# A change to a kernel

A Trainium2 kernel in Tile. Each change is traced through the code before it is run; then its result is given, and at the end why.

## The inputs

From the reference program:

~~~python
D_MODEL = 1024
BATCH = 1
SEQ = 256
DEPTH = 2
GRID_W = 64
CTX_LEN = 256
EPS = 1e-6
N_DIR = 2
D_CONV = D_MODEL // 4
D_MLSTM = D_MODEL // 2
D_LRU = D_MODEL // 4
D_MIX = D_CONV + D_MLSTM + D_LRU
CONV_WIDTH = 31
MLSTM_HEADS = 4
MLSTM_HD = D_MLSTM // MLSTM_HEADS
MLSTM_CHUNK = 128
LRU_HEADS = 4
LRU_BW = D_LRU // LRU_HEADS
LRU_CONV_WIDTH = 4
LRU_C = 8.0
SPLITS = (D_CONV, D_CONV, D_MLSTM, D_MLSTM, D_MLSTM, D_MLSTM,
          N_DIR * MLSTM_HEADS, N_DIR * MLSTM_HEADS, D_LRU, D_LRU)
IN_COLS = sum(SPLITS)
N_GROUPS = 4
EXPERTS_PER_GROUP = 4
N_EXPERTS = N_GROUPS * EXPERTS_PER_GROUP
TOP_K = 2
D_EXPERT = 512
kernel_name = 'hybrid_conv_mlstm_rglru_hmoe_dit'
~~~

The reference program's inputs, by name, type and shape:

~~~text
x: float32 [1, 256, 1024]
c: float32 [1, 1024]
ctx: float32 [1, 256, 1024]
c_ctx: float32 [1024]
w_mod: float32 [2, 1024, 6144]
b_mod: float32 [2, 6144]
norm1_g: float32 [2, 1024]
norm2_g: float32 [2, 1024]
w_in: float32 [2, 1024, 3088]
conv_w: float32 [2, 31, 256]
conv_b: float32 [2, 256]
conv_ln_g: float32 [2, 256]
conv_ln_b: float32 [2, 256]
mlstm_b_i: float32 [2, 2, 4]
mlstm_b_f: float32 [2, 2, 4]
mlstm_norm_g: float32 [2, 512]
lru_conv_w: float32 [2, 2, 4, 256]
lru_conv_b: float32 [2, 2, 256]
lru_w_a: float32 [2, 2, 4, 64, 64]
lru_b_a: float32 [2, 2, 256]
lru_w_x: float32 [2, 2, 4, 64, 64]
lru_b_x: float32 [2, 2, 256]
lru_lambda: float32 [2, 2, 256]
w_out: float32 [2, 1024, 1024]
w_rg: float32 [2, 1024, 4]
b_rg: float32 [2, 4]
w_re: float32 [2, 1024, 16]
b_re: float32 [2, 16]
w_gate: float32 [2, 16, 1024, 512]
w_up: float32 [2, 16, 1024, 512]
w_down: float32 [2, 16, 512, 1024]
final_g: float32 [1024]
~~~

## The kernel

This version passes the check below. Parts that the changes do not touch are left out, as marked.

~~~python
from contextlib import ExitStack
import concourse.bass as bass
import concourse.tile as tile
from concourse import mybir
from concourse._compat import with_exitstack
F32 = mybir.dt.float32
F32R = mybir.dt.float32r
I32 = mybir.dt.int32
AF = mybir.ActivationFunctionType
OP = mybir.AluOpType
AX = mybir.AxisListType
P = 128
D = 1024
KC = 8
NE = 16
EPS = 1e-6
BIG = 1e30
DH = 128
NTAP = 31
C_IDENT, C_MB0, C_MB1, C_TRI0, C_TRI1, C_STRICT, C_IOTA = [128 * i for i in range(7)]
C_MISC = 128 * 7
NCONST = C_MISC + 32
RING = 7
OVER = 3
NPE = 1
BP = (2, 3)
ENGS = [mybir.EngineType.PE, mybir.EngineType.Activation, mybir.EngineType.DVE]
RING2 = (2, 4)
START = {mybir.EngineType.Activation, mybir.EngineType.DVE, mybir.EngineType.Pool, mybir.EngineType.SP}
LOE = ((0, 1), (0, 1), (0, 1), (0, 1))
ORDER = [4 * g + j for j in range(4) for g in (0, 2, 1, 3)]
@with_exitstack
def hybrid_kernel(ctx, tc, x, c, cx, c_ctx, w_mod, b_mod, norm1_g, norm2_g, w_in, conv_w, conv_b, conv_ln_g,
# ... lines 34 to 37 left out
    V, S, G, T = nc.vector, nc.scalar, nc.gpsimd, nc.tensor
    keep = ctx.enter_context(tc.tile_pool(name="keep", bufs=1))
    ring = ctx.enter_context(tc.tile_pool(name="ring", bufs=RING))
    dram = ctx.enter_context(tc.tile_pool(name="dram", bufs=1, space=bass.MemoryType.DRAM))
    box = {}
    def show(name, ap):
        if dbg is not None and name in dbg:
            nc.sync.dma_start(dbg[name], ap)
    Yd = dram.tile([NE - NPE, P, D], F32, name="Yd", tag="Yd")
    cnt = [0]
    def bank(shape=(P, 512)):
        cnt[0] += 1
        return box["ps"].tile(list(shape), F32, tag="ps", name=f"ps{cnt[0]}", bufs=box["nps"])
    def kt(shape, dt=F32, name=None, tag=None, bufs=1):
        return keep.tile(list(shape), dt, name=name, tag=tag or name, bufs=bufs)
    blob = kt([P, NCONST], name="blob")
    nc.sync.dma_start(blob[:, 0:P], consts[:, 0:P])
    ident = blob[:, C_IDENT:C_IDENT + P]
# ... lines 56 to 64 left out
    def halves(a):
        return a[0].rearrange("(i p) d -> p i d", p=P)
    def hload(a, name, tag, pool=None):
        t = (pool or keep).tile([P, 2, D], F32, name=name, tag=tag, bufs=1)
        nc.sync.dma_start(t, halves(a))
        return t
    def pair(tag, name, dt=F32):
        return [kt([P, 4, 512], dt, name=f"{name}{h}", tag=f"{tag}{h}") for h in "ab"]
# ... lines 73 to 75 left out
    def rows(a, s, **kw):
        return a.rearrange(s, **kw)
# ... lines 78 to 90 left out
    rts = []
    def load_rows(gi, eng):
        rt = box["rows"][:, gi]
        o = 0
        for name, ap in groups[gi]:
            n = ap.shape[0]
            eng.dma_start(rt[o:o + n, :], ap)
            col[name] = (gi, o, n)
            o += n
        rts.append((rt, o))
    def columns(gi):
        rt, o = rts[gi]
        pc = kt([P, o], name=f"pc{gi}")
        ps = bank()
        T.transpose(ps[:, :o], rt[:o, :], ident[:o, :o])
        V.tensor_copy(pc, ps[:, :o])
        for name, _ in groups[gi]:
            _, o0, n = col[name]
            col[name] = pc[:, o0:o0 + n]
    cS = kt([P, KC, 32], name="cS")
    V.memset(cS, 0.0)
    cwh = kt([P, 2 * NTAP * 2], name="cwh")
# ... lines 113 to 115 left out
    def first_columns():
        columns(0)
        S.activation(cS[:, :, 0], col["c"], AF.Silu)
        S.activation(cS[:, :, 1], col["cc"], AF.Silu)
    def other_columns():
        for gi in (2, 3):
            columns(gi)
        V.tensor_scalar(cwh, col["cw"], 0.5, None, op0=OP.mult)
        for name, t in halfs.items():
            V.tensor_scalar(t, col[name], 0.5, None, op0=OP.mult)
        lam = col["lam"]
        lsp = kt([P, 8], name="lsp")
        lt = kt([P, 8], name="lt")
        V.tensor_scalar(lt, lam, -1.0, 0.0, op0=OP.mult, op1=OP.max)
        V.scalar_tensor_tensor(lsp, lam, -1.0, lam, op0=OP.mult, op1=OP.min)
        S.activation(lsp, lsp, AF.Exp)
        S.activation(lsp, lsp, AF.Ln, bias=onec)
        V.tensor_tensor(lsp, lsp, lt, op=OP.add)
        V.tensor_scalar(scol, lsp, -4.0, None, op0=OP.mult)
        V.tensor_scalar(snh, lsp, 2.0, None, op0=OP.mult)
    bif, brt = [], []
    def load_biases():
        for l in range(2):
            t = kt([P, 16], name=f"bif{l}")
            nc.gpsimd.dma_start(t[:, 0:8], mlstm_b_i[l].rearrange("d h -> (d h)").partition_broadcast(P))
            nc.gpsimd.dma_start(t[:, 8:16], mlstm_b_f[l].rearrange("d h -> (d h)").partition_broadcast(P))
            bif.append(t)
            t = kt([P, 20], name=f"brt{l}")
            nc.gpsimd.dma_start(t[:, 0:4], b_rg[l].partition_broadcast(P))
            nc.gpsimd.dma_start(t[:, 4:20], b_re[l].partition_broadcast(P))
            brt.append(t)
    modc = [kt([P, 48, 2], name=f"modc{l}") for l in range(2)]
    s1 = [kt([P, KC, 2], name=f"s1_{l}") for l in range(2)]
    s2 = [kt([P, KC, 2], name=f"s2_{l}") for l in range(2)]
    wn = [0]
    def wtile(src, shape, pool=None):
        wn[0] += 1
        t = (pool or ring).tile(list(shape), F32, tag="w", name=f"w{wn[0]}")
        nc.sync.dma_start(t, src)
        return t
    def split(eng, hi, lo, raw):
        S.copy(hi, raw)
        eng.tensor_tensor(lo, raw, hi.bitcast(F32), op=OP.subtract)
    def wpair(w, a):
        raw = wcols(w, a)
        wn[0] += 1
        return raw, *[ring.tile([P, KC, 256], F32R, tag="w", name=f"w{wn[0]}{p}") for p in "hl"]
    def whalf(raw, hi, lo, hf):
        sl = slice(4 * hf, 4 * hf + 4)
        split((V, G)[hf], hi[:, sl], lo[:, sl], raw[:, sl])
    def wsplit(w, a):
        r = wpair(w, a)
        for hf in range(2):
            whalf(*r, hf)
        return r[1:]
    def wcols(w, a, n=256):
        return wtile(w[:, a:a + n].rearrange("(k p) f -> p k f", p=P), [P, KC, n])
    def mod_ld(l, q):
        return [wcols(w_mod[l], q * 512 + hf * 256) for hf in range(2)]
    def mod_mm(l, q, tmp, ws=None):
        ps = bank()
        for hf in range(2):
            w = ws[hf] if ws else wcols(w_mod[l], q * 512 + hf * 256)
            for k in range(KC):
                j = k % 4
                T.matmul(ps[32 * j:32 * j + 32, hf * 256:hf * 256 + 256], cS[:, k, :], w[:, k, :],
                         start=(k < 4), stop=(k >= 4))
        mp = tmp.tile([P, 512], F32, tag="t2", name=f"mp{l}_{q}")
        S.copy(mp, ps)
        return mp
    def mod_fin(l, q, mp):
        ps2 = bank([P, 4, P])
        for f in range(4):
            T.transpose(ps2[:, f, :], mp[:, f * P:f * P + P], ident)
        mc = modc[l][:, 4 * q:4 * q + 4, :]
        V.tensor_reduce(mc, ps2.rearrange("p f (j m) -> p f m j", m=32)[:, :, 0:2, :], axis=AX.X, op=OP.add)
        b = col[f"bm{l}"][:, 4 * q:4 * q + 4]
        V.tensor_tensor(mc, mc, b.unsqueeze(2).to_broadcast([P, 4, 2]), op=OP.add)
    def mod_pair(l, q, tmp):
        mod_fin(l, q, mod_mm(l, q, tmp))
    def mod_scale(dst, l, ch, g, a=0, b=KC):
        for m in range(2):
            V.scalar_tensor_tensor(dst[l][:, a:b, m], modc[l][:, 8 * ch + a:8 * ch + b, m], 1.0,
                                   col[g][:, 8 * l + a:8 * l + b], op0=OP.add, op1=OP.mult)
    def gate_rows(l, ch, pool, tag, ms, bufs=1):
        g = {}
        for m in ms:
            t = pool.tile([P, D], F32, tag=tag, name=f"gr{l}_{ch}_{m}", bufs=bufs)
            for hf in range(2):
                ps = bank()
                for f in range(4):
                    k = 8 * ch + 4 * hf + f
                    T.transpose(ps[:, f * P:f * P + P], modc[l][:, k, m:m + 1].to_broadcast([P, P]), ident)
                S.copy(t[:, hf * 512:hf * 512 + 512], ps)
            g[m] = t
        return g
    def rstd_of(h, ss, junk, sq=None):
        if sq is None:
            for i in range(2):
                S.activation(junk[i], h[:, i, :], AF.Square, accum_out=ss[:, 0, i:i + 1])
        else:
            V.tensor_reduce(ss[:, 0, :], sq, axis=AX.X, op=OP.add)
        V.tensor_scalar(ss[:, 1, :], ss[:, 0, :], 1.0 / D, EPS, op0=OP.mult, op1=OP.add)
        G.tensor_tensor(ss[:, 2, :], ss[:, 1, :], mhalf[:, 0:2], op=OP.pow)
        return ss[:, 2]
    def norm_nat(h, xs, r):
        for i in range(2):
            V.tensor_scalar(xs[i], h[i], r[:, i:i + 1], None, op0=OP.mult)
        return xs
    def norm_t(xs, kp):
        ps = bank([P, 2, 2, P])
        for kk in range(2):
            k = 2 * kp + kk
            for i in range(2):
                T.transpose(ps[:, kk, i, :], xs[i][:, k * P:k * P + P], ident)
        return ps
    def norm_ev(ps, kp, m, l, sc, ch, dst, lo, c0, perm, tmp, tag="t2", eng=None):
        k2 = slice(2 * (kp % 2), 2 * (kp % 2) + 2)
        d = dst[kp // 2][:, k2, c0:c0 + 256]
        if lo is not None:
            cnt[0] += 1
            raw = tmp.tile([P, 2, 256], F32, tag, f"un{cnt[0]}")
        srcs = [ps[:, kk].rearrange("p i t -> p (i t)") for kk in range(2)]
        if perm:
            srcs = [a.rearrange("p (r w) -> p r w", r=4) for a in srcs]
        def put(eng, t, kk):
            k = 2 * kp + kk
            o = t[:, kk].rearrange("p (w r) -> p r w", r=4) if perm else t[:, kk]
            if eng is S:
                S.activation(o, srcs[kk], AF.Identity, bias=modc[l][:, 8 * ch + k, m:m + 1],
                             scale=sc[l][:, k, m:m + 1])
            else:
                V.tensor_scalar(o, srcs[kk], sc[l][:, k, m:m + 1], modc[l][:, 8 * ch + k, m:m + 1],
                                op0=OP.mult, op1=OP.add)
        if lo is None:
            put(S, d, 0)
            put(V, d, 1)
        else:
            for e, t in ((S, d), (V, raw)):
                for kk in range(2):
                    put(e, t, kk)
        if lo is not None:
            (eng or V).tensor_tensor(lo[kp // 2][:, k2, c0:c0 + 256], raw, d.bitcast(F32), op=OP.subtract)
    def norm_T(xs, m, l, sc, ch, dst, lo, c0, perm, tmp):
        for kp in range(4):
            norm_ev(norm_t(xs, kp), kp, m, l, sc, ch, dst, lo, c0, perm, tmp, eng=(V, G)[LOE[kp][m]])
    def thin0(ps, w, srcs, n, ks):
        for si, src in enumerate(srcs):
            for k in ks:
                j = k % 4
                T.matmul(ps[32 * j:32 * j + 32, :n], w[:, k, :], src[k // 4][:, k % 4, :n],
                         start=(si == 0 and k < 4), stop=(si == len(srcs) - 1 and k >= 4))
    def thin1(w, srcs, nt, tmp, name, ps=None):
        n = nt * P
        if ps is None:
            ps = bank()
            thin0(ps, w, srcs, n, range(KC))
        sb = tmp.tile([P, 512], F32, tag="t2", name=f"{name}s")
        S.copy(sb[:, :n], ps[:, :n])
        return sb
    def thin2(sb, nt):
        ps2 = bank([P, 4, P])
        for i in range(nt):
            T.transpose(ps2[:, i, :], sb[:, i * P:i * P + P], ident)
        return ps2.rearrange("p i (j m) -> p i m j", m=32)[:, 0:nt]
    def mixer(l, hs, fill):
        last = l == 1
        nseq = 1 if last else 2
        NO = 256 * nseq
        nto = 2 * nseq
        with tc.tile_pool(name=f"mx{l}", bufs=1, reuse_waits="tile") as mx, \
                tc.tile_pool(name=f"mp{l}", bufs=1, space=bass.MemoryType.PSUM, reuse_waits="tile") as mps:
            box["ps"], box["nps"] = mps, 8
            NB = {"t2": 4, "t4": 4, "q4": 6, "sm": 4}
            class tmp:
                @staticmethod
                def tile(shape, dt, tag, name, bufs=None):
                    return mx.tile(list(shape), dt, tag=tag, name=name, bufs=bufs or NB[tag])
            def t4(name, shape):
                return tmp.tile(shape, F32, "t4", f"{name}{l}")
            def q4(name, shape):
                return tmp.tile(shape, F32, "q4", f"{name}{l}")
            def t2(name, shape=(P, 512)):
                return tmp.tile(shape, F32, "t2", f"{name}{l}")
            def sm(name, shape, dt=F32, tag=None):
                return mx.tile(list(shape), dt, name=f"{name}{l}", tag=tag or name)
            def pump(n=1):
                for _ in range(n):
                    late = box.pop("late", None)
                    if fill:
                        box["late"] = fill.pop(0)(tmp)
                    if late:
                        late()
            ngh = sm("ngh", [P, 512])
            def ld_ngh():
                nc.sync.dma_start(ngh, mlstm_norm_g[l].partition_broadcast(P))
            def half_ngh():
                V.tensor_scalar(ngh, ngh, 0.5, None, op0=OP.mult)
            def thin_w():
                w = sm("w16", [P, KC, 32])
                V.memset(w, 0.0)
                nc.sync.dma_start(w[:, :, 0:16], w_in[l, :, 2560:2576].rearrange("(k p) e -> p k e", p=P))
                return w
            if l == 0:
                mn = tc.manual_schedule(engines=START)
                mn.__enter__()
                box["rows"] = sm("rows", [P, 4, P], tag="D")
                load_rows(0, nc.scalar)
                load_rows(1, nc.scalar)
                nc.gpsimd.dma_start(blob[:, P:], consts[:, P:])
                for gi in (2, 3):
                    load_rows(gi, nc.gpsimd)
                load_biases()
                warm = sm("warm", [P, 1])
                S.activation(warm, onec, AF.Silu)
                mw = {0: mod_ld(0, 0)}
                xin = [hload(x, "xl", "hl"), hload(cx, "xc", "B", mx)]
                mw[2] = mod_ld(0, 2)
                w16 = thin_w()
                wx = wpair(w_in[l], 2576)
                for q in (1, 3):
                    mw[q] = mod_ld(0, q)
                ld_ngh()
                first_columns()
                uh = pair("uT", f"uh{l}", F32R)
                ul = pair("uL", f"ul{l}", F32R)
                xs, pss = [], {}
                def into(m):
                    h = xin[m]
                    x2 = [t4(f"xs{m}{i}", [P, D]) for i in range(2)]
                    xs.append(norm_nat([h[:, i, :] for i in range(2)], x2, rstd_of(h, sm(f"ss{m}", [P, 3, 2]), x2)))
                def turn(kps):
                    for m in range(2):
                        for kp in kps:
                            pss[kp, m] = norm_t(xs[m], kp)
                def ev(kps):
                    for kp in kps:
                        for m in range(2):
                            norm_ev(pss[kp, m], kp, m, l, s1, 0, uh, ul, 256 * m, False, tmp, "q4", (V, G)[m])
                mp0 = mod_mm(0, 0, tmp, mw[0])
                columns(1)
                mod_fin(0, 0, mp0)
                into(0)
                into(1)
                turn((0, 1))
                whalf(*wx, 0)
                mp2 = mod_mm(0, 2, tmp, mw[2])
                whalf(*wx, 1)
                mod_fin(0, 2, mp2)
                mod_scale(s1, 0, 1, "n1", 0, 4)
                w0 = [wx[1:]]
                ev((0, 1))
            else:
                uh, ul = box["u"]
                w16 = thin_w()
                w0 = box["w0"]
                ld_ngh()
                half_ngh()
            def U(u, k):
                return u[k // 4][:, k % 4, :]
            def zT(w, c0, n, ps=None, ks=range(KC), js=range(3)):
                if ps is None:
                    ps = bank()
                hi, lo = w
                for j in js:
                    a, b = ((hi, uh), (lo, uh), (hi, ul))[j]
                    for k in ks:
                        T.matmul(ps[:, :n], a[:, k, c0:c0 + P], U(b, k)[:, :n], start=(j == 0 and k == 0),
                                 stop=(j == 2 and k == KC - 1))
                return ps
            def znat(ws, i):
                ps = bank()
                for hp, (hi, lo) in enumerate(ws):
                    j = 0
                    for a, b in ((hi, uh), (lo, uh), (hi, ul)):
                        for k in range(KC):
                            T.matmul(ps[:, 256 * hp:256 * hp + 256], U(b, k)[:, i * P:i * P + P], a[:, k, :],
                                     start=(j == 0), stop=(j == 3 * KC - 1))
                            j += 1
                return ps
            u32 = [[t.bitcast(F32) for t in u] for u in (uh, ul)]
            gps, zps = None, [None] * 2
            if l == 0:
                gps, zps = bank(), [bank() for _ in range(2)]
                def z_part(ks, js):
                    for ch in range(2):
                        zT(w0[0], ch * P, 512, zps[ch], ks, js)
                lo4, hi4 = range(4), range(4, KC)
                z_part(lo4, (0, 1))
                mp1 = mod_mm(0, 1, tmp, mw[1])
                turn((2, 3))
                mod_fin(0, 1, mp1)
                mp3 = mod_mm(0, 3, tmp, mw[3])
                thin0(gps, w16, u32, 512, lo4)
                mod_fin(0, 3, mp3)
                mod_scale(s1, 0, 1, "n1", 4, KC)
                ev((2, 3))
                z_part(lo4, (2,))
                other_columns()
                half_ngh()
                z_part(hi4, (0, 1))
                thin0(gps, w16, u32, 512, hi4)
                z_part(hi4, (2,))
                mn.__exit__(None, None, None)
            bd = sm("bd", [P, 2, 2, 2, P])
            V.memset(bd, 0.0)
            for wi, w in enumerate((lru_w_a, lru_w_x)):
                for e in range(2):
                    for d in range(2):
                        nc.sync.dma_start(bd[64 * e:64 * e + 64, wi, d, :, 64 * e:64 * e + 64],
                                          w[l, d].rearrange("(q e) i o -> e i q o", e=2)[e])
            AB = sm("AB", [P, 4, 64])
# ... lines 428 to 433 left out
            LT = sm("LT", [64, 4])
# ... lines 435 to 442 left out
            def gates1():
                gt["s"] = thin1(w16, u32, 4, tmp, f"g{l}", gps)
            def gates2():
                pg = thin2(gt["s"], 4)
                V.tensor_reduce(ig, pg[:, :, 0:16, :], axis=AX.X, op=OP.add)
                V.tensor_tensor(ig, ig, bif[l][:, None, :].to_broadcast([P, 4, 16]), op=OP.add)
                V.tensor_scalar(fm, ig[:, :, 8:16], 0.0, None, op0=OP.min)
                V.scalar_tensor_tensor(fe, ig[:, :, 8:16], -1.0, ig[:, :, 8:16], op0=OP.mult, op1=OP.min)
                S.activation(fe, fe, AF.Exp)
                S.activation(fe, fe, AF.Ln, bias=onec)
                for d in range(2):
                    V.tensor_tensor(Lf[:, :, 32 * d:32 * d + 4], fm[:, :, 4 * d:4 * d + 4],
                                    fe[:, :, 4 * d:4 * d + 4], op=OP.subtract)
            def gates3():
                pb = bank([P, 4, 4, 4])
                for d in range(2):
                    T.matmul(pb[:, d], tri[d], Lf[:, :, 32 * d:32 * d + 4], start=True, stop=True)
                    T.matmul(pb[:, 2 + d], ones, Lf[:, :, 32 * d:32 * d + 4], start=True, stop=True)
                for d in range(2):
                    V.tensor_copy(Bn[:, :, 4 * d:4 * d + 4], pb[:, d])
                    V.tensor_copy(Tb[:, :, 4 * d:4 * d + 4], pb[:, 2 + d])
                    V.tensor_tensor(AB[:, :, 32 * d:32 * d + 4], ig[:, :, 4 * d:4 * d + 4],
                                    Bn[:, :, 4 * d:4 * d + 4], op=OP.subtract)
                plt = bank([64, 4, 2])
                for i in range(4):
                    T.matmul(plt[:, i, :], Lf[:, i, :], ones[:, 0:2], start=True, stop=True)
                V.tensor_copy(LT, plt[:, :, 0])
            def gates4():
                AT = t2("AT", (64, 4, P))
# ... lines 472 to 475 left out
                MT = t2("MT", (64, 4, P))
# ... lines 477 to 488 left out
            def gates5():
                pmn = bank([P, 4, 64])
                for i in range(4):
                    T.transpose(pmn[:, i, :], gt["MT"][:, i, :], ident[:64, :64])
                for d in range(2):
                    V.tensor_copy(Mn[:, :, 4 * d:4 * d + 4], pmn[:, :, 32 * d:32 * d + 4])
                V.tensor_tensor(emt, Mn, Bn, op=OP.add)
                S.activation(emt, emt, AF.Exp, scale=-1.0)
# ... lines 497 to 544 left out
            else:
                qT = kt([P, 4, 512], name=f"qT{l}", tag="hl")
            kT = sm("kT", [P, 4, 512], tag="B")
            def z_x(wx):
                gates1()
                for ch in range(2):
                    ps = zps[ch] or zT(wx, ch * P, 512)
                    S.copy(xp[:, ch, :, 3:259], ps.rearrange("p (s t) -> p s t", s=2))
                    if last or ch == 0:
                        (gates2, gates3)[ch]()
                    lru_taps(ch)
            def z_conv(wv, wg, between):
                for ch in range(2):
                    pg = zT(wg, ch * P, NO)
                    tg = t2(f"tg{ch}")
                    S.activation(tg[:, :NO], pg[:, :NO], AF.Tanh, scale=0.5)
                    between[2 * ch]()
                    pv = zT(wv, ch * P, NO)
                    V.scalar_tensor_tensor(cb[:, ch, :, 15:271], tg[:, :NO].rearrange("p (s t) -> p s t", t=256), 1.0,
                                           pv[:, :NO].rearrange("p (s t) -> p s t", t=256), op0=OP.add, op1=OP.mult)
                    between[2 * ch + 1]()
            def z_qk(off, dst, n, scl, between):
                for hp in range(2):
                    w = wsplit(w_in[l], off + 256 * hp)
                    for hh in range(2):
                        ps = zT(w, hh * P, n)
                        S.activation(dst[:, 2 * hp + hh, :n], ps[:, :n], AF.Copy, scale=scl)
                        between[2 * hp + hh]()
                    pump()
            def none():
                pass
            chain = (gates4, lambda: lru_scan(0), gates5, lambda: lru_scan(1))
            if last:
                z_conv(w0[0], w0[1], (none,) * 4)
                z_x(wsplit(w_in[l], 2576))
                z_qk(512, qT, NO, DH ** -0.5, chain)
            else:
                z_x(w0[0])
                chain = (gates3, *chain)
                z_conv(wsplit(w_in[l], 0), wsplit(w_in[l], 256), chain[:4])
                z_qk(512, qT, NO, DH ** -0.5, (chain[4], none, none, none))
            z_qk(1024, kT, 512, 1.0, (none,) * 4)
            for ch in range(2):
                for j in range(NTAP):
                    wcol = cwh[:, (l * NTAP + j) * 2 + ch:(l * NTAP + j) * 2 + ch + 1]
                    src = cb[:, ch, :, j:j + 256]
# ... lines 591 to 593 left out
                    else:
                        V.scalar_tensor_tensor(acc[:, ch], src, wcol, acc[:, ch], op0=OP.mult, op1=OP.add)
            wr = kt([P, KC, 32], name=f"wr{l}", tag="wr")
            G.memset(wr, 0.0)
            nc.sync.dma_start(wr[:, :, 0:4], w_rg[l].rearrange("(k p) e -> p k e", p=P))
            nc.sync.dma_start(wr[:, :, 4:20], w_re[l].rearrange("(k p) e -> p k e", p=P))
            box["wr"] = wr
            STs = {}
            def st_tile(i):
                pS = bank([P, 4, P])
                for hd in range(4):
                    T.matmul(pS[:, hd, :], kT[:, hd, i * P:i * P + P], qT[:, hd, i * P:i * P + P],
                             start=True, stop=True)
                STs[i] = tmp.tile([P, 4, P], F32, "st", f"st{l}_{i}", 2)
                S.copy(STs[i], pS)
# ... lines 609 to 615 left out
            def chunk_a(n):
                X2_, kw2, qs2 = (q4(f"{s}{n}", [P, 2, 4, P]) if ok else None
                                 for s, ok in (("X", not last or n >= 2), ("kw", n < 3),
                                               ("qs", n > 0 and (not last or n >= 2))))
                for d in range(2):
                    i = orders[d][n]
                    outp = (i < 2) or not last
                    pM = bank([P, 4, P])
                    for hd in range(4):
                        T.transpose(pM[:, hd, :], Mn[:, i, 4 * d + hd:4 * d + hd + 1].to_broadcast([P, P]), ident)
                    e = P - 1 if d == 0 else 0
                    nx = tmp.tile([P, 16], F32, "nx", f"nx{l}_{n}_{d}", 6)
# ... lines 628 to 644 left out
                    if outp:
                        X = X2_[:, d]
# ... lines 647 to 658 left out
            def chunk_b(n):
                for d in range(2):
                    i, outp, nx, kw, X, qs = ch_[n, d]
                    Cd = Cs[d]
                    if outp:
                        dn = tmp.tile([P, 8], F32, "dn", f"dn{l}_{n}_{d}", 4)
# ... lines 665 to 705 left out
            def v_tile(i):
                ps = znat(wvs, i)
                S.copy(va[:, i, :, 0:P], ps.rearrange("p (h e) -> p h e", h=4))
# ... lines 709 to 728 left out
            def ln_in():
                for i in range(nto):
                    ps = bank([P, 2, P])
                    for ch in range(2):
                        T.transpose(ps[:, ch, :], acc[:, ch].rearrange("p s t -> p (s t)")[:, i * P:i * P + P], ident)
                    flat = ps.rearrange("p c e -> p (c e)")
                    V.bn_stats(bst[:, i, :], flat)
                    V.bn_aggr(bag[:, i, 0:2], bst[:, i, :])
                    V.tensor_scalar(bag[:, i, 2:3], bag[:, i, 1:2], EPS, None, op0=OP.add)
                    G.tensor_tensor(bag[:, i, 3:4], bag[:, i, 2:3], mhalf[:, 0:1], op=OP.pow)
                    V.tensor_scalar(xnat[:, i, :], flat, bag[:, i, 0:1], bag[:, i, 3:4], op0=OP.subtract, op1=OP.mult)
            def unperm(t, *src):
                if last:
                    return (t.rearrange("p (r w) -> p w r", r=4),
                            *(a.rearrange("p (w r) -> p w r", r=4) for a in src))
                return (t, *src)
# ... lines 745 to 780 left out
            def o_tile(i):
                ps = znat(wos, i)
                ogs[i] = og = t2(f"og{i}")
                S.activation(og, ps, AF.Tanh, scale=0.5)
                V.scalar_tensor_tensor(og, og, 1.0, ngh, op0=OP.add, op1=OP.mult)
            def fin_a(i):
                mst = tmp.tile([P, 4, 6], F32, "mst", f"mst{l}_{i}", 2)
                mag = tmp.tile([P, 4, 4], F32, "mag", f"mag{l}_{i}", 2)
# ... lines 789 to 798 left out
            def fin_b(i):
                ps = bank([P, 4, P])
                for hd in range(4):
                    T.transpose(ps[:, hd, :], hacc[:, i, hd * P:hd * P + P], ident)
                if last:
                    hi, lo = (m.rearrange("p h (r w) -> p h w r", r=4)[:, :, 32 * i:32 * i + 32, :]
                              for m in (mixM[0], mixM[1]))
                    src = ps.rearrange("p h (w r) -> p h w r", r=4)
                    for hd in range(4):
                        split(V, hi[:, hd], lo[:, hd], src[:, hd])
                else:
                    split(V, mixM[0][:, i], mixM[1][:, i], ps)
# ... lines 811 to 834 left out
            def MX(p, k, i):
                if 2 <= k < 6:
                    return mixM[p][:, k - 2, i * P:i * P + P] if last else mixM[p][:, i, k - 2, :]
                return (mixOh, mixOl)[p][:, k % 4, i * P:i * P + P]
# ... lines 839 to 870 left out
    def moe(l, hs, fill):
        last = l == 1
        NT = 2 if last else 4
        NTOK = NT * P
        with tc.tile_pool(name=f"mo{l}", bufs=1, reuse_waits="tile") as mo, \
                tc.tile_pool(name=f"op{l}", bufs=1, space=bass.MemoryType.PSUM, reuse_waits="tile") as ops:
            box["ps"], box["nps"] = ops, 4 if last else 6
            NB = {"t2": 3, "t4": 2, "gr": NT // 2, "sm": 4, "t8": 2, "Y": 2 if last else 3, "Yp": 2}
            yp = "Yp" if last else "t4"
            pec = range(0 if last else NE - NPE, NE)
            def mt(name, shape, dt=F32, tag=None, bufs=1):
                return mo.tile(list(shape), dt, name=f"{name}{l}", tag=tag or name, bufs=bufs)
            class tmp:
                @staticmethod
                def tile(shape, dt, tag, name, bufs=None):
                    return mo.tile(list(shape), dt, tag=tag, name=name, bufs=bufs or NB[tag])
# ... lines 887 to 890 left out
            def ewt(src, shape):
                wn[0] += 1
                ne[0] += 1
                kind = slots[ne[0] % len(slots)]
                if kind == "r":
                    t = ring.tile(list(shape), F32, tag="w", name=f"w{wn[0]}")
                elif kind == "m":
                    t = mo.tile(list(shape), F32, tag="w2", name=f"w{wn[0]}", bufs=RING2[l])
                else:
                    t = kt(shape, name=f"w{wn[0]}", tag=kind)
                nc.sync.dma_start(t, src)
                return t
            def pump(n=1):
                for _ in range(n):
                    late = box.pop("late", None)
                    if fill:
                        box["late"] = fill.pop(0)(tmp)
                    if late:
                        late()
            if not last:
                vh = mt("vh", [P, NT, D], F32R)
            def flush():
                if "late" in box:
                    box.pop("late")()
# ... lines 915 to 928 left out
            def bc(t, n=4):
                return t.unsqueeze(2).to_broadcast([P, NT, n])
            m4 = [mt(f"m4_{j}", [P, NT, 4]) for j in range(6)]
            m1 = [mt(f"m1_{j}", [P, NT]) for j in range(8)]
            def first_max(src, oh, mx_):
                V.tensor_reduce(mx_, src, axis=AX.X, op=OP.max)
                V.tensor_tensor(oh, src, bc(mx_), op=OP.is_ge)
                V.tensor_tensor(oh, oh, d4, op=OP.mult)
                V.tensor_reduce(m1[7], oh, axis=AX.X, op=OP.max)
                V.tensor_tensor(oh, oh, bc(m1[7]), op=OP.is_equal)
# ... lines 939 to 951 left out
            def spread(A, oh):
                V.tensor_tensor(A, ohg.unsqueeze(3).to_broadcast([P, NT, 4, 4]),
                                oh[:, :, None, :].to_broadcast([P, NT, 4, 4]), op=OP.mult)
            V.tensor_tensor(el, oh1, oh2, op=OP.add)
            spread(AA, el)
            AA = AA.rearrange("p i g j -> p i (g j)")
# ... lines 958 to 962 left out
            def onehot(pr):
                P2 = tmp.tile([P, NT, 256], F32R, "t4", f"P2_{l}_{pr}")
                for j in range(2):
                    e = ORDER[2 * pr + j]
                    for i in range(NT):
                        V.tensor_scalar(P2[:, i, j * P:j * P + P], iota1, pm1[:, i, e:e + 1], None, op0=OP.is_equal)
                XT = tmp.tile([P, KC, 256], F32, "t8", f"XT{l}_{pr}")
                st[pr] = XT, P2
# ... lines 971 to 1061 left out
            X2 = ops.tile([P, 512], F32, name=f"X2_{l}", tag="X2")
            Y2 = ops.tile([P, 512], F32, name=f"Y2_{l}", tag="Y2")
# ... lines 1064 to 1066 left out
            if last:
                X1 = ops.tile([P, 512], F32, name="X1", tag="X1")
                Z.append(ops.tile([P, 512], F32, name="Y3", tag="Y3"))
# ... lines 1070 to 1072 left out
            def ahead(done, less=0):
                while len(wt) < min(6 * NE, 6 * done + len(slots) - less):
                    x, j = divmod(len(wt), 6)
                    e = ORDER[x]
                    if j < 4:
                        w, hf = (w_gate, w_up)[j % 2], j // 2
                        src = w[l, e, 512 * hf:512 * hf + 512, :].rearrange("(k p) f -> p k f", p=P)
                        wt.append(ewt(src, [P, 4, 512]))
                    else:
                        hf = j - 4
                        src = w_down[l, e, 256 * hf:256 * hf + 256, :].rearrange("(k p) f -> p k f", p=P)
                        wt.append(ewt(src, [P, 2, D]))
            def load_w(x):
                g0, u0, g1, u1, d0, d1 = wt[6 * x:6 * x + 6]
                return [g0, g1, u0, u1, d0, d1]
            def gu(x, b, ps, ws):
                XT = st[x // 2][0]
                w, q = (64, 512) if b is None else (32, 256)
                c0 = (x % 2) * P + 32 * (b or 0)
                o0 = 256 * ((b or 0) % 2)
                for k in range(KC):
                    for t in range(P // w):
                        g, f0 = (t, 0) if b is None else (t // 2, 256 * (t % 2))
                        T.matmul(ps[w * t:w * t + w, o0:o0 + q], XT[:, k, c0:c0 + w],
                                 ws[2 * g + k // 4][:, k % 4, f0:f0 + q], start=(k == 0), stop=(k == KC - 1))
            def evac(x, b, ps):
                gs = tmp.tile([P, 512], F32, "t2", f"gs{l}_{x}_{b}")
                if x in pec:
                    V.tensor_tensor(gs.rearrange("p (b f) -> p b f", b=2), ps.rearrange("p (b f) -> p b f", b=2),
                                    Wc[:, x, 2 * b:2 * b + 2].unsqueeze(2).to_broadcast([P, 2, 256]), op=OP.mult)
                else:
                    S.copy(gs, ps)
                return gs
            def act(x, b, gs):
# ... lines 1107 to 1109 left out
                sg = tmp.tile([P, 4, 64], F32, "sg", f"sg{l}_{x}_{b}", 2)
                hT = tmp.tile([P, 4, 64], F32, "hT", f"hT{l}_{x}_{b}", 3)
# ... lines 1112 to 1121 left out
            def down(b, hT, ps, ws):
                w, q = (64, 512) if b == 0 else (32, 256)
                o0 = 256 if b == 2 else 0
                for k in range(4):
                    if b == 0:
                        hk = hT[:, k, :]
                    else:
                        hk = hT[:, 2 * (b - 1) + k % 2, 32 * (k // 2):32 * (k // 2) + 32]
                    for t in range(P // w):
                        T.matmul(ps[w * t:w * t + w, o0:o0 + q], hk, ws[4 + k // 2][:, k % 2, q * t:q * t + q],
                                 start=(k == 0), stop=(k == 3))
            pt_ = {}
            pend = []
            def prep(x):
# ... lines 1136 to 1147 left out
                if last:
                    PT = tmp.tile([P, 2, NT * P], F32R, "PT", f"PT{l}_{x}", 2)
                else:
                    if x == pec[0]:
                        box["PT"] = tmp.tile([P, 2, 2, NT * P], F32R, "t8", f"PT{l}")
                    PT = box["PT"][:, x - pec[0]]
# ... lines 1154 to 1157 left out
            def down_w(b, hT, ws):
                for k in range(4):
                    for h in range(2):
                        r0 = 64 * (h ^ b)
                        T.matmul(Z[h][r0:r0 + 64, :], hT[:, k, :], ws[4 + k // 2][:, k % 2, 512 * h:512 * h + 512],
                                 start=(k == 0), stop=(k == 3))
            def spread_y(x, ms):
                ys = {}
                for m in ms:
                    whole = x == NE - 1
                    if whole:
                        t2 = tmp.tile([P, 2, 512], F32, yp, f"yt{l}_{x}_{m}")
                    for h in range(2):
# ... lines 1171 to 1174 left out
                        t = tmp.tile([P, 512], F32, "Y", f"yt{l}_{x}_{m}{h}")
                        y2 = tmp.tile([P, 2, 512], F32R, yp, f"y2{l}_{x}_{m}{h}")
# ... lines 1177 to 1180 left out
            def totals():
                return [yas[i][:, 0] if yas and i < taken[0] else hs[i // 2][:, i % 2] for i in range(NT)]
            def to_tokens(x, ys, src, dst=None):
                dst = dst or src
                ts = [2 * m + ii for m in range(NT // 2) if (m, 0) in ys for ii in range(2)]
                for i in ts:
                    for h in range(2):
                        ps = bank()
                        pt = pt_[x][:, h, i * P:i * P + P]
                        for j, y in enumerate(ys[i // 2, h]):
                            T.matmul(ps, pt if len(ys[i // 2, h]) == 2 else pt.bitcast(F32), y, start=(j == 0),
                                     stop=(j == len(ys[i // 2, h]) - 1))
                        sl = slice(512 * h, 512 * h + 512)
                        V.tensor_tensor(dst[i][:, sl], src[i][:, sl], ps, op=OP.add)
            def store(x, b, ps, n_s):
                Y = tmp.tile([P, 512], F32, "Y", f"Y{l}_{x}_{b}")
                if b == 0:
                    S.copy(Y, ps)
                    nc.scalar.dma_start(Yd[x, 0:64, :].rearrange("s (h f) -> h s f", f=512), Y)
                else:
                    V.tensor_copy(Y, ps)
                    for c in range(2):
                        s0 = 64 + 32 * c
                        nc.scalar.dma_start(Yd[x, s0:s0 + 32, :].rearrange("s (h f) -> h s f", f=256),
                                            Y[:, 256 * c:256 * c + 256], cond=(n_s > s0))
            def overflow():
                n_any = nc.values_load(cnti[0:1, NE:NE + 1], min_val=0, max_val=NTOK)
                with tc.If(n_any > P):
                    cw = mt("cw", [P, NT, NE + 1])
                    cw2 = mt("cw2", [P, NT, NE])
                    fh = tmp.tile([P, 2, 512], F32, yp, f"fh{l}")
                    V.memset(cw, 0.0)
                    V.scalar_tensor_tensor(cw[:, :, 0:NE], pm1, float(P) + 0.5, Wt, op0=OP.is_gt, op1=OP.mult)
                    with tc.For_i(0, NE, 1) as ei:
                        def lw(w, k, c0):
                            wn[0] += 1
                            t = tmp.tile([P, 512], F32, "Y", f"w{wn[0]}")
                            nc.scalar.dma_start(t, w[l][bass.ds(ei, 1), k * P:k * P + P, c0:c0 + 512]
                                                .rearrange("o p f -> p (o f)"))
                            return t
                        for m in range(NT // 2):
                            for w in (w_gate, w_up):
                                pw = [bank(), bank()]
                                for k in range(KC):
                                    wk = lw(w, k, 0)
                                    vn = tmp.tile([P, 2, P], F32, "sg", f"vn{m}{k}", 2)
# ... lines 1227 to 1233 left out
                                    vk = tmp.tile([P, 2, P], F32, "hT", f"vk{m}{k}", 3)
# ... lines 1235 to 1243 left out
                            for i in range(2):
# ... lines 1245 to 1248 left out
                                ht = tmp.tile([P, 512], F32, "t2", f"ft{m}{i}")
                                V.tensor_copy(ht, pt)
                                hts.append(ht)
                            for hf in range(2):
# ... lines 1253 to 1258 left out
                                for i in range(2):
                                    hh = hs[m][:, i, sl]
                                    yt = tmp.tile([P, 512], F32, "t2", f"fy{m}{hf}{i}")
# ... lines 1262 to 1266 left out
            def fetch():
                Yf = Yd.rearrange("e s d -> (e s) d")
                for i in range(NT):
                    if i % 2 == 0:
                        ya = mt(f"ya{i}", [P, 2, 2, D], tag=("vh", "vl")[i // 2])
                    yas.append(ya[:, i % 2])
                    for cc in range(2):
                        G.indirect_dma_start(out=yas[i][:, cc, :], out_offset=None, in_=Yf,
                                             in_offset=bass.IndirectOffsetOnAxis(ap=rowi[:, cc, i:i + 1], axis=0),
                                             bounds_check=(NE - NPE) * P - 1, oob_is_err=False)
            def gate(ts):
                ps = bank()
                T.matmul(ps[:, 0:2 * NT], ident, wsel.rearrange("p c i -> p (c i)"), start=True, stop=True)
                ws2 = mt(f"ws2{ts[0]}", [P, 2, NT])
                V.tensor_copy(ws2, ps[:, 0:2 * NT].rearrange("p (c i) -> p c i", c=2))
                return ts, ws2
            def take(ts, ws2):
                taken[0] += len(ts)
                for i in ts:
                    h, y = hs[i // 2][:, i % 2, :], yas[i]
                    S.activation(y[:, 0, :], y[:, 0, :], AF.Copy, scale=ws2[:, 0, i:i + 1])
                    for hf in range(2):
                        sl = slice(512 * hf, 512 * hf + 512)
                        V.scalar_tensor_tensor(y[:, 0, sl], y[:, 1, sl], ws2[:, 1, i:i + 1], y[:, 0, sl],
                                               op0=OP.mult, op1=OP.add)
                        V.tensor_tensor(y[:, 0, sl], y[:, 0, sl], gr[i // 2][:, sl], op=OP.mult)
                        G.tensor_tensor(y[:, 0, sl], h[:, sl], y[:, 0, sl], op=OP.add)
            def count(x):
                e = ORDER[x]
                return T.value_load(cnti[0:1, e:e + 1], min_val=0, max_val=NTOK)
            n_next = count(0)
            ahead(0)
            for x in range(NE):
                e = ORDER[x]
                ws = load_w(x)
                if last and x == NE - 2:
                    fin = tmp.tile([P, 2, D], F32, "t8", "fin")
# ... lines 1304 to 1405 left out
            if last:
                ys = spread_y(NE - 1, (0,))
                xn = tmp.tile([P, 2, D], F32, "t8", "xn")
                ss = [tmp.tile([P, 4], F32, "sm", f"fs{i}") for i in range(2)]
# ... lines 1410 to 1427 left out
    def mod_late(l, q, tmp):
        mp = mod_mm(l, q, tmp)
        def fin():
            mod_fin(l, q, mp)
            if (l, q) == (1, 3):
                mod_scale(s1, 1, 1, "n1")
        return fin
# ... lines 1435 to 1440 left out
_INS = ['x', 'c', 'ctx', 'c_ctx', 'w_mod', 'b_mod', 'norm1_g', 'norm2_g', 'w_in', 'conv_w', 'conv_b', 'conv_ln_g',
# ... lines 1442 to 1444 left out
_OUTS = [((1, 256, 1024), 'float32')]
# ... lines 1446 to 1465 left out
def kernel(**inputs):
# ... lines 1467 to 1473 left out
    for name in _INS + ['consts']:
        a = _constants() if name == 'consts' else _np.ascontiguousarray(inputs[name])
        arrays[f"in_{name}_dram"] = a
        args.append(nc.dram_tensor(f"in_{name}_dram", a.shape, _mybir.dt.from_np(a.dtype), kind="ExternalInput").ap())
    for i, (shape, dtype) in enumerate(_OUTS):
        dt = _mybir.dt.from_np(_np.dtype(dtype))
        args.append(nc.dram_tensor(f"out_{i}_dram", shape, dt, kind="ExternalOutput").ap())
# ... lines 1481 to 1486 left out
~~~

## The check

Each version is built for the chip and then run in the instruction-level simulator with its race detector on. The run must end, and the outputs must be finite and agree with the reference within bounds. A version can fail by a data race, a semaphore race, a deadlock, NaN or inf, wrong values, a read of memory that it has not written, or a refusal by the build. The simulator fills memory that was never written with NaN and refuses most reads of bytes that still belong to an earlier tile. Tile gives a tile its slot at its first write; tiles of one tag take their slots in the order in which the code first writes them, while other ready work may be reordered; a deadlock over slots is found when the kernel is built.

## Change 1, to the kernel above

~~~diff
--- before.py
+++ after.py
@@ -156,10 +156,11 @@
     def split(eng, hi, lo, raw):
         S.copy(hi, raw)
         eng.tensor_tensor(lo, raw, hi.bitcast(F32), op=OP.subtract)
-    def wpair(w, a):
+    def wpair(w, a, lo=None):
         raw = wcols(w, a)
         wn[0] += 1
-        return raw, *[ring.tile([P, KC, 256], F32R, tag="w", name=f"w{wn[0]}{p}") for p in "hl"]
+        return raw, *[(lo if p == "l" and lo is not None else None) or
+                      ring.tile([P, KC, 256], F32R, tag="w", name=f"w{wn[0]}{p}") for p in "hl"]
     def whalf(raw, hi, lo, hf):
         sl = slice(4 * hf, 4 * hf + 4)
         split((V, G)[hf], hi[:, sl], lo[:, sl], raw[:, sl])
@@ -229,7 +230,7 @@
             for i in range(2):
                 T.transpose(ps[:, kk, i, :], xs[i][:, k * P:k * P + P], ident)
         return ps
-    def norm_ev(ps, kp, m, l, sc, ch, dst, lo, c0, perm, tmp, tag="t2", eng=None):
+    def norm_ev(ps, kp, m, l, sc, ch, dst, lo, c0, perm, tmp, tag="t2", eng=None, both=None):
         k2 = slice(2 * (kp % 2), 2 * (kp % 2) + 2)
         d = dst[kp // 2][:, k2, c0:c0 + 256]
         if lo is not None:
@@ -250,21 +251,27 @@
         if lo is None:
             put(S, d, 0)
             put(V, d, 1)
-        else:
+        elif both is None:
             for e, t in ((S, d), (V, raw)):
                 for kk in range(2):
                     put(e, t, kk)
+        else:
+            both.append(([lambda kk=kk: put((S, V)[m], d, kk) for kk in range(2)],
+                         [lambda kk=kk: put((V, S)[m], raw, kk) for kk in range(2)],
+                         lambda: (eng or V).tensor_tensor(lo[kp // 2][:, k2, c0:c0 + 256], raw, d.bitcast(F32),
+                                                          op=OP.subtract)))
+            return
         if lo is not None:
             (eng or V).tensor_tensor(lo[kp // 2][:, k2, c0:c0 + 256], raw, d.bitcast(F32), op=OP.subtract)
     def norm_T(xs, m, l, sc, ch, dst, lo, c0, perm, tmp):
         for kp in range(4):
             norm_ev(norm_t(xs, kp), kp, m, l, sc, ch, dst, lo, c0, perm, tmp, eng=(V, G)[LOE[kp][m]])
-    def thin0(ps, w, srcs, n, ks):
+    def thin0(ps, w, srcs, n, ks, last=True, first=True):
         for si, src in enumerate(srcs):
             for k in ks:
                 j = k % 4
                 T.matmul(ps[32 * j:32 * j + 32, :n], w[:, k, :], src[k // 4][:, k % 4, :n],
-                         start=(si == 0 and k < 4), stop=(si == len(srcs) - 1 and k >= 4))
+                         start=(first and si == 0 and k < 4), stop=(last and si == len(srcs) - 1 and k >= 4))
     def thin1(w, srcs, nt, tmp, name, ps=None):
         n = nt * P
         if ps is None:
@@ -322,7 +329,6 @@
                 box["rows"] = sm("rows", [P, 4, P], tag="D")
                 load_rows(0, nc.scalar)
                 load_rows(1, nc.scalar)
-                nc.gpsimd.dma_start(blob[:, P:], consts[:, P:])
                 for gi in (2, 3):
                     load_rows(gi, nc.gpsimd)
                 load_biases()
@@ -332,9 +338,11 @@
                 xin = [hload(x, "xl", "hl"), hload(cx, "xc", "B", mx)]
                 mw[2] = mod_ld(0, 2)
                 w16 = thin_w()
-                wx = wpair(w_in[l], 2576)
+                wx = wpair(w_in[l], 2576, sm("wxl", [P, KC, 256], F32R, tag="C"))
                 for q in (1, 3):
                     mw[q] = mod_ld(0, q)
+                wg = wpair(w_in[l], 256)
+                nc.sync.dma_start(blob[:, P:], consts[:, P:])
                 ld_ngh()
                 first_columns()
                 uh = pair("uT", f"uh{l}", F32R)
@@ -349,22 +357,40 @@
                         for kp in kps:
                             pss[kp, m] = norm_t(xs[m], kp)
                 def ev(kps):
+                    both = []
                     for kp in kps:
                         for m in range(2):
-                            norm_ev(pss[kp, m], kp, m, l, s1, 0, uh, ul, 256 * m, False, tmp, "q4", (V, G)[m])
+                            norm_ev(pss[kp, m], kp, m, l, s1, 0, uh, ul, 256 * m, False, tmp, "q4", (V, G)[m], both)
+                    for hi, _, _ in both:
+                        for f in hi:
+                            f()
+                    for _, un, _ in both:
+                        for f in un:
+                            f()
+                    for _, _, lo in both:
+                        lo()
+                def warm_up(n):
+                    for _ in range(n):
+                        T.matmul(wps[:, 0:P], ident, ident, start=True, stop=True)
                 mp0 = mod_mm(0, 0, tmp, mw[0])
                 columns(1)
                 mod_fin(0, 0, mp0)
+                wps = bank()
+                warm_up(7)
                 into(0)
                 into(1)
                 turn((0, 1))
-                whalf(*wx, 0)
                 mp2 = mod_mm(0, 2, tmp, mw[2])
+                warm_up(3)
+                w0 = [wx[1:]]
+                sl = slice(0, 4)
+                V.tensor_copy(wx[1][:, sl], wx[0][:, sl])
+                G.tensor_tensor(wx[2][:, sl], wx[0][:, sl], wx[1][:, sl].bitcast(F32), op=OP.subtract)
+                mod_fin(0, 2, mp2)
+                warm_up(6)
+                mod_scale(s1, 0, 1, "n1", 0, 4)
+                ev((0, 1))
                 whalf(*wx, 1)
-                mod_fin(0, 2, mp2)
-                mod_scale(s1, 0, 1, "n1", 0, 4)
-                w0 = [wx[1:]]
-                ev((0, 1))
             else:
                 uh, ul = box["u"]
                 w16 = thin_w()
@@ -396,7 +422,8 @@
             u32 = [[t.bitcast(F32) for t in u] for u in (uh, ul)]
             gps, zps = None, [None] * 2
             if l == 0:
-                gps, zps = bank(), [bank() for _ in range(2)]
+                zps = [bank() for _ in range(2)]
+                gps = wps
                 def z_part(ks, js):
                     for ch in range(2):
                         zT(w0[0], ch * P, 512, zps[ch], ks, js)
@@ -405,17 +432,22 @@
                 mp1 = mod_mm(0, 1, tmp, mw[1])
                 turn((2, 3))
                 mod_fin(0, 1, mp1)
+                other_columns()
+                thin0(gps, w16, u32[:1], 512, lo4, False)
                 mp3 = mod_mm(0, 3, tmp, mw[3])
-                thin0(gps, w16, u32, 512, lo4)
+                warm_up(0)
                 mod_fin(0, 3, mp3)
+                z_part(lo4, (2,))
+                thin0(gps, w16, u32[1:], 512, lo4, False, False)
                 mod_scale(s1, 0, 1, "n1", 4, KC)
                 ev((2, 3))
-                z_part(lo4, (2,))
-                other_columns()
+                z_part(hi4, (0, 1))
+                thin0(gps, w16, u32[:1], 512, hi4, False, False)
+                for hf in range(2):
+                    whalf(*wg, hf)
                 half_ngh()
-                z_part(hi4, (0, 1))
-                thin0(gps, w16, u32, 512, hi4)
                 z_part(hi4, (2,))
+                thin0(gps, w16, u32[1:], 512, hi4, True, False)
                 mn.__exit__(None, None, None)
             bd = sm("bd", [P, 2, 2, 2, P])
             V.memset(bd, 0.0)
@@ -581,7 +613,7 @@
             else:
                 z_x(w0[0])
                 chain = (gates3, *chain)
-                z_conv(wsplit(w_in[l], 0), wsplit(w_in[l], 256), chain[:4])
+                z_conv(wsplit(w_in[l], 0), wg[1:], chain[:4])
                 z_qk(512, qT, NO, DH ** -0.5, (chain[4], none, none, none))
             z_qk(1024, kT, 512, 1.0, (none,) * 4)
             for ch in range(2):
~~~

### Trace

1. Hunks in order.
- `wpair` gains `lo`: a given tile replaces the ring's low part.
- `norm_ev` gains `both`, which collects lambdas instead of issuing.
- `thin0` gains `last` and `first`, which mask the stop and start flags.
- The `blob[:, P:]` load leaves the Pool queue and goes to SP, after the new `wg = wpair(w_in[l], 256)`.
- `wx`'s low part goes to `sm("wxl", ..., tag="C")`.
- `ev` issues all high parts, then all raws, then all lows.
- `warm_up` writes `wps[:, 0:P]`. The first half split of `wx` moves behind `mod_mm(0, 2)`, on V and G.
- `gps = wps`, so one bank is taken earlier.
- The calls of `thin0`, `z_part`, `other_columns` and `half_ngh` are rearranged, and `wg` is split there.
- `z_conv` gets `wg[1:]`.

2. Does `wpair` still return (raw, hi, lo)? For p = "h" the conditional gives None, so `or` makes a ring tile. For p = "l" with `wxl` given, the tile object is taken. `wx[1:]` is (hi, lo), with `wxl` [P, 8, 256] F32R, the shape `zT` indexes. `wg` has no `lo`, so both its parts come from the ring.

3. Do the deferred lambdas bind the right values? Each `norm_ev` call has its own `put`, `d`, `raw`, `kp`, `k2`, `m`; `kk=kk` is fixed as a default. `return` skips the old subtract. For m = 0, S writes `d` and V writes `raw`; for m = 1 they swap. `put` tests `eng is S`, so both forms exist. V writing F32R into SBUF is also done by `onehot`. The low is `raw - d`, so high plus low reproduces `raw` whichever engine rounded. G touches only `raw`, `d` and `lo`, all in SBUF, which satisfies the rule that GpSimd has no PSUM access.

4. S and V both read one bank of `pss`: can they collide? The Trainium skill's PSUM page makes read against read of one bank and quadrant a collision. Both reads go through the same Tile tile, so the tracked bank dependency orders the two engines. The new issue order changes only which is first.

5. `q4` slots. `ev((0, 1))` makes four `raw` tiles, all live before the first low; `q4` has six. `ev((2, 3))` makes four more: two find empty slots, and the others need two lows of the first call, issued earlier on V and G. Nothing in that earlier work depends on the second call.

6. Ring slots, seven, by first write: 1,2 `mw[0]`; 3,4 `mw[2]`; 5 `wx` raw; 6,7 `mw[1]`; 8,9 `mw[3]`; 10 `wg` raw; 11 `wx` hi; 12,13 `wg` hi and lo. Tiles 8 and 9 take slots freed by `mod_mm(0, 0)`. Tiles 10 and 11 need `mw[2]` released, by `mod_mm(0, 2)`. The `V.tensor_copy(wx[1][:, sl], ...)` is written after that call, and its matmuls do not need it. Tiles 12 and 13 come after `ev((2, 3))`; by then `mw[1]`, `mw[3]` and `wx` raw have had their readers. After them `wsplit(w_in[l], 0)` brings raw, hi, lo: with `wx` hi and three `wg` tiles that is seven. The next `wsplit` can take `wg` raw, whose readers are in `whalf`.

7. SP now stalls at `wg` raw until `mod_mm(0, 2)` has read `mw[2]`, with `blob[:, P:]` and `ngh` behind it. Is anything before `mod_mm(0, 2)` waiting for them? `first_columns`, `columns` and `warm_up` need `ident`, loaded by the unchanged `blob[:, 0:P]`. `ngh` is first used in `half_ngh`, later. `warm` reads `onec`, and `rstd_of` reads `mhalf`; their definitions lie in omitted lines. Were `onec` a slice of the late part, `S.activation(warm, onec, AF.Silu)` would now precede its writer. Were `mhalf` one, `turn((0, 1))` would wait for SP, while `mp2`'s bank is first written after `turn`: a cycle.

8. What the printed constants say about it: the named fields are identity, two MB, two triangular, strict, iota and 32 miscellaneous columns. `ones` is a full stationary operand and has no named 128-column field; so at least this constant is made otherwise. The printed lines do not show where `onec` and `mhalf` live, and no guess is made; this stays an open risk. Other printed readers of late fields, such as `tri` in `gates3` and `iota1` in the experts, follow the load in code.

9. Banks, eight, by first write: 1 `columns(0)`, 2 `mp0`, 3 `columns(1)`, 4 fin, 5 `wps`, 6-9 first `turn`, 10 `mp2`, 11 fin, 12,13 `zps`, 14 `mp1`, 15-18 second `turn`, 19 fin, 20,21 `other_columns`, 22 `mp3`, 23 fin. Bank 10 needs an early one, freed by `mp0`'s copy. At 13, live are 5-9 and 12; 10 and 11 have earlier evacuations. At 18, live are 5, 12-18, eight, and 14 is copied by an S instruction already issued. Then 19, 20, 21, 22 and 23 pass through the one remaining slot, each freed by V or S work placed before the next: reduce, copy, copy, copy. `ev((2, 3))` frees 15-18. No such evacuation needs a bank that waits for it.

10. Does `other_columns` placed earlier lock V and S? V runs up to `lsp`, S runs Exp and Ln, V continues; S's `mp1` copy precedes and its `mp3` copy follows. Its `rows` groups 2 and 3 come on the Pool queue from before. No cross wait appears.

11. Flags in `gps`. Warm-up matmuls use start and stop, and are ordered as writes of the same tile before `thin0`. First call: si = 0, k = 0..3, start for j = 0..3, 512 columns, one quadrant each. Second, `u32[1:]` lo4: `first=False`, no start. Third, `u32[:1]` hi4: none, no stop. Fourth: `last=True`, si = 0 equals len - 1, stop at k = 4..7. The sixteen products each appear once. The start clears its own quadrant only, as the Trainium skill's PSUM page gives the zero region, and `mod_mm` uses other banks in between.

12. `zps`: `z_part(lo4, (0, 1))` holds the start at j = 0, k = 0; lo4 with j 2; hi4 with (0, 1); hi4 with j 2 holds the stop at k = 7. Every (j, k) occurs once. Operand halves: `wx` 0:4 is written by V and G, 4:8 by `whalf(*wx, 1)`, both before the uses. `uh` and `ul` 4:8 come from `ev((2, 3))`, ahead of hi4.

13. `wg` is split over both halves before `z_conv` reads it as (hi, lo), and columns 256 match the former `wsplit(w_in[l], 256)`. In layer 1 the `last` branch never names it.

14. Tag "C" in `mx`: its other tiles lie in omitted lines, so no total can be formed. `wxl`'s last reader is the `z_part` work before `zps` is evacuated; a later tile of that tag only waits for PE.

15. Weighing: no printed line leaves bytes unwritten, a flag wrong or a slot cycle. The riskiest new access is the late `blob[:, P:]` load behind a stalled SP queue; for its printed users `ident` is covered by `blob[:, 0:P]` and the rest come later, with `onec` and `mhalf` undecided. Should that fail, it would be a deadlock or an unwritten read. The forecast is a pass.

Verdict before the run: it passes the check (chance of passing: 73 in 100).

### Result

The version passed the check.

## Why change 1 passed

A near version deadlocked:

~~~text
DeadlockException: Deadlock detected!
Tile wr1_8665 (needed by I-8666, InstMemset from kernel.py::628) is waiting for a slot of tag 'wr' of pool 'keep' (bufs=1); all of that tag's slots are held by wr0_1207.
Tile cb0_526 (needed by I-527, InstMemset from kernel.py::567) is waiting for a slot of tag 't4' of pool 'mx0' (bufs=4); all of that tag's slots are held by xs000_207, xs010_208, xs100_216, xs110_217.
Tile w6l_144 (needed by I-268, InstTensorTensor from kernel.py::387) is waiting for a slot of tag 'w' of pool 'ring' (bufs=7); all of that tag's slots are held by w10_151, w11_153, w5_141, w6h_143, w7_145, w8_147, w9_149.
[cut]
~~~

From that version to this one:

~~~diff
--- before.py
+++ after.py
@@ -157,8 +157,9 @@
         S.copy(hi, raw)
         eng.tensor_tensor(lo, raw, hi.bitcast(F32), op=OP.subtract)
-    def wpair(w, a):
+    def wpair(w, a, lo=None):
         raw = wcols(w, a)
         wn[0] += 1
-        return raw, *[ring.tile([P, KC, 256], F32R, tag="w", name=f"w{wn[0]}{p}") for p in "hl"]
+        return raw, *[(lo if p == "l" and lo is not None else None) or
+                      ring.tile([P, KC, 256], F32R, tag="w", name=f"w{wn[0]}{p}") for p in "hl"]
     def whalf(raw, hi, lo, hf):
         sl = slice(4 * hf, 4 * hf + 4)
@@ -338,5 +339,5 @@
                 mw[2] = mod_ld(0, 2)
                 w16 = thin_w()
-                wx = wpair(w_in[l], 2576)
+                wx = wpair(w_in[l], 2576, sm("wxl", [P, KC, 256], F32R, tag="C"))
                 for q in (1, 3):
                     mw[q] = mod_ld(0, q)
~~~

The easiest place to break is tag "w" of `ring`, `RING = 7`. By first write the printed code gives `mw[0]` two, `mw[2]` two, `wx` raw, `mw[1]` two, `mw[3]` two, `wg` raw, then `wx` hi. That is eleven tiles. Four releases are needed, and `mod_mm(0, 0)` and `mod_mm(0, 2)` supply them.

In the near version `wx`'s low part was the twelfth and needed a fifth release. The message lists the seven holders: w5, w7, w8, w9, w10, w11, w6h. w5 (`wx` raw) cannot be freed, because the waiting `G.tensor_tensor(wx[2][:, sl], wx[0][:, sl], ...)` still reads it. w6h and w11 have later readers. w7 to w10 are `mw[1]` and `mw[3]`, whose `mod_mm` calls stand after `z_part(lo4, (0, 1))`, and that reads `wx`'s low part. What held `mod_mm(0, 1)` back in the scheduler is likely this order; the message names only the tiles. The waits for `cb0` (the `xs` tiles, which `turn((2, 3))` still reads) and `wr1` are likely consequences.

`sm("wxl", [P, KC, 256], F32R, tag="C")` takes the low part out of the ring, so the split runs and w5 can go. The deciding rule, a slot at first write in code order, comes from the stated check; that all seven slots were still held comes from the message.

On a chip. No chip run of this version is shown, and a pass in the simulator leaves that open.

The trace in hindsight. Step 6 decided it: it places `wx` hi eleventh, waiting on `mw[2]`, and keeps `wx`'s low part out of the ring. The near version's message agrees with that order and names the same seven tiles as holders. Recounts hold: eight banks live at the eighteenth, sixteen `gps` products, six `q4` slots. Step 7's doubt rested on left-out lines; the pass shows that neither `onec` nor `mhalf` needed the late `blob[:, P:]` load, or there would have been an unwritten read or the cycle it describes. Step 14's open space for tag "C" is settled by the build. The last step called the `blob` load riskiest, while the ring was the tighter place.

To carry over. When loads are prefetched into a ring before a split whose outputs share that ring, number the tiles by first write and check that each one's slot is freed by work that neither needs that tile itself nor stands, in an order that is kept, after work that needs it.
